# A change to a kernel

A Trainium2 kernel in raw Bass. Each change is traced through the code before it is run; then its result is given, and at the end why.

## The inputs

From the reference program:

~~~python
D_MODEL = 1024
BATCH = 1
SEQ = 1024
DEPTH = 2
GRID_W = 64
CTX_LEN = 256
N_EVEN = (DEPTH + 1) // 2
N_ODD = DEPTH // 2
D_FF = -(-(8 * D_MODEL) // (3 * 256)) * 256
NORM_EPS = 1e-6
D_HY = D_MODEL // 2
HY_ORDER = 2
HY_SHORT = 3
HY_EMB = 33
HY_BANDS = (HY_EMB - 1) // 2
HY_FILTER_ORDER = 64
HY_FAST_DECAY = 0.3
HY_SLOW_DECAY = 1.5
HY_TARGET = 1e-2
MLA_HEADS = 8
MLA_NOPE = 64
MLA_ROPE = 32
MLA_V = 64
MLA_Q_RANK = 384
MLA_KV_RANK = 256
MLA_SCALE = (MLA_NOPE + MLA_ROPE) ** -0.5
ROPE_AXIS = MLA_ROPE // 2
ROPE_BASE = 10000.0
Q_BLOCK = 128
EVEN_IN = (HY_ORDER + 1) * D_HY + MLA_Q_RANK + MLA_KV_RANK + MLA_ROPE
EVEN_MIX = D_HY + MLA_HEADS * MLA_V
D_RNN = 1280
RG_BLOCKS = 10
RG_BW = D_RNN // RG_BLOCKS
RG_CONV = 4
RG_C = 8.0
kernel_name = 'hybrid_hyena_mla_rglru_flow_block'
~~~

The reference program's inputs, by name, type and shape:

~~~text
x: float32 [1, 1024, 1024]
c: float32 [1, 1024]
ctx: float32 [1, 256, 1024]
c_ctx: float32 [1024]
ada_w: float32 [2, 1024, 6144]
ada_b: float32 [2, 6144]
norm1_g: float32 [2, 1024]
norm2_g: float32 [2, 1024]
ffn_w_in: float32 [2, 1024, 5632]
ffn_w_out: float32 [2, 2816, 1024]
ev_w_in: float32 [1, 1024, 2208]
hy_short_w: float32 [1, 3, 1536]
hy_short_b: float32 [1, 1536]
hy_w1: float32 [1, 33, 64]
hy_b1: float32 [1, 64]
hy_w2: float32 [1, 64, 64]
hy_b2: float32 [1, 64]
hy_w3: float32 [1, 64, 1024]
hy_freq: float32 [1, 64]
hy_bias: float32 [1, 2, 512]
mla_q_norm_g: float32 [1, 384]
mla_w_uq: float32 [1, 384, 768]
mla_kv_norm_g: float32 [1, 256]
mla_w_ukv: float32 [1, 256, 1024]
mla_qk_g_q: float32 [1, 96]
mla_qk_g_k: float32 [1, 96]
ev_w_out: float32 [1, 1024, 1024]
rg_w_in: float32 [1, 1024, 2560]
rg_conv_w: float32 [1, 4, 1280]
rg_conv_b: float32 [1, 1280]
rg_w_a: float32 [1, 2, 10, 128, 128]
rg_b_a: float32 [1, 2, 1280]
rg_w_x: float32 [1, 2, 10, 128, 128]
rg_b_x: float32 [1, 2, 1280]
rg_lambda: float32 [1, 2, 1280]
rg_w_out: float32 [1, 1280, 1024]
~~~

## The kernel

This version passes the check below. Parts that the changes do not touch are left out, as marked.

~~~python
import math
from contextlib import ExitStack, contextmanager
import numpy as np
import concourse.bass as bass
from concourse import mybir
F32 = mybir.dt.float32
F32R = mybir.dt.float32r
ACT = mybir.ActivationFunctionType
ALU = mybir.AluOpType
AX_X = mybir.AxisListType.X
P = 128
D = 1024
KT = D // P
LAT, CTX = 1024, 256
T = LAT + CTX
NT = T // P
# ... lines 17 to 23 left out
Q_RANK, KV_RANK, ROPE = 384, 256, 32
NOPE, VD, HEADS = 64, 64, 8
QD = NOPE + ROPE
LT = (Q_RANK + KV_RANK) // P
MLA_SCALE = QD ** -0.5
D_RNN = 1280
RT = D_RNN // P
HID_F = 64
EMB = 33
GRID_W = 64
BANK = 512
CHUNKS = {T: [(0, 512), (512, 512), (1024, 256)], LAT: [(0, 512), (512, 512)]}
N_LAT, R_LAT, M_LAT = 1536, 12, 8
N_CTX, R_CTX, M_CTX = 384, 3, 2
ORDER_LAT = [0, 6, 1, 2, 3, 4, 5]
ORDER_CTX = [0, 4]
# ... lines 40 to 52 left out
SS0 = 2000
WS = KT * P
W0 = SS0 + T
S0 = W0 + 2 * WS
X0 = S0 + 4 * WS
H0 = X0 + KT * T
R0 = H0 + 2 * KT * T
END = (229368 - BASE) // 32 * 8
ATT0 = END - 4 * T
CONSTS = {}
_at = C0
for _name, _len in (("ident", P), ("ones", P), ("mods", 2 * 96), ("coef", 4 * 32), ("gains", 4 * KT), ("ada_b", 2 * 48),
                    ("hy_w", 12 * 3), ("hy_b", 12), ("hy_bias", 8), ("mlp", 3), ("cc", 16), ("silu_c", 16),
                    ("g_lat", 5), ("rg_w", 40), ("rg_b", 10), ("rg_ba", 40), ("rg_lam", 20), ("rg_sp", 80),
# ... lines 67 to 73 stand in the diff
FFN_PAIRS = GROUPS * 3
PHASES = [Phase("ev_in", 9, 9), Phase("ev_out", 4, 4), Phase("ffn0", FFN_PAIRS, GROUPS * 6),
          Phase("rg_in", RT, 3 * RT), Phase("rg_out", KT, KT // 2), Phase("ffn1", FFN_PAIRS, GROUPS * 6)]
PH = {}
_w = _a = 0
for _p in PHASES:
    _p.w0, _p.a0, _p.last = _w, _a, _p is PHASES[-1]
    _w += _p.pairs
    _a += _p.uses
    PH[_p.name] = _p
ALL_PAIRS = _w
class Steps:
    def __init__(self, eng, sem):
        self.eng, self.sem, self.n, self.extra = eng, sem, 0, 0
# ... lines 88 to 96 left out
        before = self.n
# ... lines 98 to 102 left out
class Kernel:
    def __init__(self, nc, ctx, dram):
        self.nc, self.ctx, self.d, self.placed = nc, ctx, dram, {}
        self.bank = ctx.enter_context(nc.psum_tensor("bank", [P, 8, BANK], F32))
        self.acc = [self.bank[:, 3 * s:3 * s + 3, :].rearrange("p b n -> p (b n)") for s in range(2)]
        self.w = [self.at(f"w_raw{s}", W0 + s * WS, [P, WS]) for s in range(2)]
        self.w_hi = [self.at(f"w_hi{s}", S0 + 2 * s * WS, [P, WS], F32R) for s in range(2)]
        self.w_lo = [self.at(f"w_lo{s}", S0 + (2 * s + 1) * WS, [P, WS], F32R) for s in range(2)]
        self.x = self.at("x", X0, [P, KT, T])
        self.h_hi = self.at("h_hi", H0, [P, KT, T], F32R)
        self.h_lo = self.at("h_lo", H0 + KT * T, [P, KT, T], F32R)
        self.ss = self.at("ss", SS0, [P, T])
        self.c = c = {name: self.at("c_" + name, at, [P, n]) for name, (at, n) in CONSTS.items()}
        self.ident, self.ones, self.mods, self.coef = c["ident"], c["ones"], c["mods"], c["coef"]
        self.gains, self.ada_b, self.cc, self.silu_c = c["gains"], c["ada_b"], c["cc"], c["silu_c"]
        self.hy_w, self.hy_b, self.hy_bias, self.mlp = c["hy_w"], c["hy_b"], c["hy_bias"], c["mlp"]
        self.g_lat, self.stat, self.rstd = c["g_lat"], c["stat"], c["rstd"]
        self.rg_w, self.rg_b, self.rg_ba = c["rg_w"], c["rg_b"], c["rg_ba"]
        self.rg_lam, self.rg_sp = c["rg_lam"], c["rg_sp"]
        self.w_full = [self.sem(f"weights_landed{s}") for s in range(2)]
        self.split_hi = [self.sem(f"weights_hi{s}") for s in range(2)]
        self.split_lo = [self.sem(f"weights_lo{s}") for s in range(2)]
        self.half_done, self.hi_ready, self.h_mid = self.sem("half_done"), self.sem("hi_ready"), self.sem("h_mid")
        self.acc_full = [self.sem(f"sums_ready{s}") for s in range(2)]
        self.acc_free = [self.sem(f"sums_read{s}") for s in range(2)]
        self.stat_full, self.ms_ready, self.sd_ready = self.sem("stat_full"), self.sem("ms_ready"), self.sem("sd_ready")
        self.diag_ready, self.bc_full, self.rr_ready = self.sem("diag_ready"), self.sem("bc_full"), self.sem("rr_ready")
        self.xr_ready, self.h_ready = self.sem("xr_ready"), self.sem("h_ready")
        self.x_new, self.sq_ready, self.ss_done = self.sem("x_new"), self.sem("sq_ready"), self.sem("ss_done")
        self.sqs = 0
    def at(self, name, word, shape, dt=F32):
        key = (word, tuple(shape), str(dt))
        if key not in self.placed:
            self.placed[key] = self.nc.alloc_sbuf_tensor_at(name, shape, dt, offset=BASE + 4 * word)
        return self.placed[key]
    def sem(self, name):
        return self.ctx.enter_context(self.nc.semaphore(name))
# ... lines 140 to 151 left out
def split_hi(k, e, s, pair, sem, count):
    e.wait_ge(k.w_full[s], pair * 16 + 16)
    e.wait_ge(sem, count)
    e.activation(k.w_hi[s][:, :], k.w[s][:, :], ACT.Copy).then_inc(k.split_hi[s], 1)
# ... lines 156 to 159 left out
def product(k, e, s, out, kt, rhs, tokens, at=0, stride=P, first=True, last=True, ready=None, base=0):
    for kk in range(kt):
# ... lines 162 to 165 left out
        passes = ((k.w_hi[s], hi), (k.w_hi[s], lo), (k.w_lo[s], hi))
        for n, (w, x) in enumerate(passes):
            for c, m in CHUNKS[tokens]:
                mm = e.matmul(out[:, c:c + m], w[:, c1:c1 + P], x[:, c:c + m],
                              start=(first and kk == 0 and n == 0), stop=(last and kk == kt - 1 and n == 2))
    return mm
def item(k, e, s, pair, use, rhs, tokens, ready=None, base=0):
    e.wait_ge(k.split_lo[s], pair + 1)
    e.wait_ge(k.acc_free[s], use + 1)
    product(k, e, s, k.acc[s], KT, rhs, tokens, ready=ready, base=base).then_inc(k.acc_full[s], 1)
NORM_TILES = [NT, NT, NT, LAT // P]
class Norm:
    def __init__(self, k, n):
        self.n, self.tiles = n, NORM_TILES[n]
        self.tokens = self.tiles * P
        self.chunks = CHUNKS[self.tokens]
        self.diag = k.at(f"diag{n}", R0, [P, T])
        self.rr = k.at(f"rr{n}", R0 + T, [P, T])
        self.xr = k.at(f"xr{n}", R0 + 2 * T, [P, 2, T])
        self.diags = sum(NORM_TILES[:n])
        self.bcs = sum(len(CHUNKS[t * P]) for t in NORM_TILES[:n])
        self.h_base = n * KT
    def tensor(self, k, e):
        if k.sqs:
            e.wait_ge(k.ss_done, k.sqs)
        for j in range(self.tiles):
            mm = e.matmul(k.bank[:, 6, j:j + 1], k.ss[:, j * P:(j + 1) * P], k.ones[:, 0:1], start=True, stop=True)
        mm.then_inc(k.stat_full, 1)
# ... lines 194 to 199 left out
    def vector(self, k, e, steps):
        t = self.tiles
        e.wait_ge(k.stat_full, self.n + 1)
        e.tensor_scalar(k.stat[:, 0:t], k.bank[:, 6, 0:t], 1.0 / D, EPS, ALU.mult, ALU.add).then_inc(k.ms_ready, 1)
# ... lines 204 to 208 left out
        e.wait_ge(k.rr_ready, self.bcs + len(self.chunks))
        def low(kk):
            e.wait_ge(k.hi_ready, self.h_base + kk + 1)
            e.tensor_tensor(k.h_lo[:, kk, 0:self.tokens], self.xr[:, kk % 2, 0:self.tokens],
                            k.h_hi[:, kk, 0:self.tokens].bitcast(F32), ALU.subtract).then_inc(k.h_ready, 1)
        for kk in range(KT):
# ... lines 215 to 221 left out
    def scalar(self, k, e):
# ... lines 223 to 225 left out
        for c, (c0, m) in enumerate(self.chunks):
            e.wait_ge(k.bc_full, self.bcs + c + 1)
            e.activation(self.rr[:, c0:c0 + m], k.bank[:, 7 - c % 2, 0:m], ACT.Copy).then_inc(k.rr_ready, 1)
        for kk in range(KT):
            e.wait_ge(k.xr_ready, self.h_base + kk + 1)
            for who, (c0, c1) in enumerate(((0, LAT), (LAT, T))[:1 + (self.tokens > LAT)]):
                at = (n * 2 + who) * 2 * KT + kk
                half = self.xr[:, kk % 2, c0:c1]
# ... lines 234 to 236 left out
            e.activation(k.h_hi[:, kk, 0:self.tokens], self.xr[:, kk % 2, 0:self.tokens], ACT.Copy
                         ).then_inc(k.hi_ready, 1)
ADA_M = 3
ADA_LOADS = 2 * 48 // ADA_M
class Stream:
    def __init__(self, k):
        words = KT * ADA_M * P
        assert H0 + 30080 + ADA_M * P <= END - words and words <= 4 * WS
        self.w = [k.at(f"ada_w{s}", at, [P, KT, ADA_M * P]) for s, at in enumerate((S0, END - words))]
        self.full = [k.sem(f"ada_landed{s}") for s in range(2)]
        self.sums = [k.sem(f"ada_sums{s}") for s in range(2)]
        self.read = [k.sem(f"ada_read{s}") for s in range(2)]
        self.stored = [k.sem(f"ada_stored{s}") for s in range(2)]
        self.columns = [k.sem(f"ada_columns{s}") for s in range(2)]
        self.row = [k.at(f"ada_row{s}", H0 + 28544 + s * ADA_M * P, [P, ADA_M * P]) for s in range(2)]
        self.out = [k.bank[0:2, 4 + s, 0:ADA_M * P] for s in range(2)]
        self.turned = [k.bank[:, 4 + s, ADA_M * P:ADA_M * (P + 2)] for s in range(2)]
        self.made = self.copied = 0
    def load(self, k, e):
        for s in range(2):
            e.dma_start(self.w[s][:, :, :], k.d["ada_w"][s]).then_inc(self.full[s], 16)
        with e.Fori(0, ADA_LOADS // 2 - 1) as i:
            for s in range(2):
                e.wait_ge(self.sums[s], i + 1)
                e.dma_start(self.w[s][:, :, :], k.d["ada_w"][i * 2 + (s + 2)]).then_inc(self.full[s], 16)
    def products(self, k, e, count):
        with e.Fori(0, count) as n:
            i = n + self.made
            for s in range(2):
                e.wait_ge(self.full[s], i * 16 + 16)
                e.wait_ge(self.stored[s], i + 1)
                for kk in range(KT):
                    mm = e.matmul(self.out[s], k.silu_c[:, 2 * kk:2 * kk + 2], self.w[s][:, kk, :],
                                  start=(kk == 0), stop=(kk == KT - 1))
                mm.then_inc(self.sums[s], 1)
            for s in range(2):
                e.wait_ge(self.read[s], i + 1)
                for m in range(ADA_M):
                    tr = e.matmul(self.turned[s][:, 2 * m:2 * m + 2], self.row[s][0:2, m * P:(m + 1) * P],
                                  k.ident[0:2, 0:2], start=True, stop=True)
                tr.then_inc(self.columns[s], 1)
        self.made += count
    def copy(self, k, e, count):
        with e.Fori(0, count) as n:
            i = n + self.copied
            for s in range(2):
                e.wait_ge(self.sums[s], i + 1)
                e.activation(self.row[s][0:2, :], self.out[s], ACT.Copy).then_inc(self.read[s], 1)
# ... lines 285 to 289 left out
    def coefficients(self, k, e, steps):
# ... lines 291 to 293 left out
        bias = k.ada_b[:, :].unsqueeze(2).to_broadcast([P, 96, 2])
        steps(e.tensor_tensor(mods, mods, bias, ALU.add))
        for n in range(4):
            gain = k.gains[:, n * KT:(n + 1) * KT]
            for who in range(2):
                shift = mods[:, 24 * n:24 * n + 8, who]
                scale = mods[:, 24 * n + 8:24 * n + 16, who]
# ... lines 301 to 304 left out
def butterfly_lat(e, steps, x, y, t):
# ... lines 306 to 311 left out
    def scale(o, a, c, lag=0):
# ... lines 313 to 345 left out
SPREAD_LAT = {0: (0,), 6: (1,), 1: (2, 3), 2: (4, 5), 3: (6, 7), 4: (8, 9), 5: (10, 11)}
SPREAD_CTX = {0: (0,), 4: (2, 3)}
# ... lines 348 to 366 left out
def prologue(k):
# ... lines 368 to 392 left out
    landed, w3_landed, mm_full, arg_ready = k.sem("f_landed"), k.sem("f_w3_landed"), k.sem("f_sums"), k.sem("f_arg")
# ... lines 394 to 398 left out
    before = [sum(npos[p] for p, _ in jobs[:j]) for j in range(5)]
    with nc.Block() as block:
        @block.sync
        def _(e):
            e.dma_start(zin[0:EMB, :], d["filter_z"]).then_inc(landed, 16)
            e.dma_start(w12[0:EMB, 0:HID_F], d["hy_w1"]).then_inc(landed, 16)
            e.dma_start(w12[0:HID_F, HID_F:2 * HID_F], d["hy_w2"]).then_inc(landed, 16)
            e.dma_start(k.mlp[0:HID_F, :], d["mlp"]).then_inc(landed, 16)
# ... lines 407 to 409 left out
            e.dma_start(k.ident[:, :], d["ident"]).then_inc(ident_landed, 16)
# ... lines 411 to 419 left out
        def _(e):
            for s in range(2):
                e.sem_inc(k.acc_free[s], 1)
                e.sem_inc(k.acc_full[s], 1)
            e.wait_ge(landed, 64)
            for c, n in CHUNKS[T]:
                mm = e.matmul(k.acc[0][0:HID_F, c:c + n], w12[0:EMB, 0:HID_F], zin[0:EMB, c:c + n], start=True, stop=True)
            mm.then_inc(mm_full, 1)
# ... lines 428 to 430 left out
            for c, n in CHUNKS[T]:
                mm = e.matmul(k.acc[0][0:HID_F, c:c + n], w12[0:HID_F, HID_F:2 * HID_F], tmp[0:HID_F, c:c + n],
                              start=True, stop=True)
            mm.then_inc(mm_full, 1)
            e.wait_ge(sin_ready, 2)
            e.wait_ge(w3_landed, 16)
            for order in range(2):
# ... lines 438 to 446 left out
                for j in (2 * order, 2 * order + 1):
                    part = jobs[j][0]
                    e.wait_ge(xh_ready, j + 1)
                    residues, spread = (ORDER_LAT, SPREAD_LAT) if part == "lat" else (ORDER_CTX, SPREAD_CTX)
                    for pos, r in enumerate(residues):
# ... lines 452 to 455 left out
                        forward(e, k, tab, xh, r, spread[r], k.bank[:, b, :], k.bank[:, b + 1, :]).then_inc(spec_full, 1)
# ... lines 457 to 460 left out
        def _(e):
# ... lines 462 to 483 left out
            for order in range(2):
                for t in range(NT):
                    g = order * NT + t
                    e.wait_ge(tile_full, g + 1)
                    e.tensor_tensor(hw[:, t, :], k.bank[:, 6 + g % 2, :], win[:, t, :], ALU.mult).then_inc(hw_ready, 1)
                e.wait_ge(hw_ready, (order + 1) * NT)
# ... lines 490 to 496 left out
                e.sem_inc(xh_ready, 1)
                e.wait_ge(spec_full, before[j + 1])
                butterfly_ctx(e, steps, hw[:, M_LAT:NT], xh)
                e.sem_inc(xh_ready, 1)
# ... lines 501 to 503 left out
        def _(e):
# ... lines 505 to 508 left out
            e.activation(sp[:, 20:40], sp[:, 0:20], ACT.Exp, scale=-1.0).then_inc(acts, 1)
# ... lines 510 to 519 left out
            for j, (part, order) in enumerate(jobs):
# ... lines 521 to 524 left out
                for pos in range(npos[part]):
# ... lines 526 to 528 left out
                    e.activation(spec[:, 2 * pos:2 * pos + 2, :], k.bank[:, b:b + 2, :], ACT.Copy).then_inc(spec_read, 1)
# ... lines 530 to 536 left out
        def _(e):
            for s in range(2):
                e.sem_inc(ada.stored[s], 1)
# ... lines 540 to 546 left out
def even_in(k):
# ... lines 548 to 557 left out
    with nc.Block() as block:
# ... lines 559 to 568 left out
        def _(e):
            norm.scalar(k, e)
            split_hi(k, e, 0, w0, k.acc_full[0], 1)
            with e.Fori(0, HP) as i:
                for s in range(2):
# ... lines 574 to 576 left out
                    e.activation(uc[:, s, :], k.acc[s][:, 0:T], ACT.Identity, scale=taps[:, i * 2 + s, 1:2],
                                 bias=k.hy_b[:, bass.ds(i * 2 + s, 1)]).then_inc(centre, 1)
            for j in range(LT + 1):
# ... lines 580 to 583 left out
                if j < LT:
                    e.activation(lat[:, j, :], k.acc[s][:, 0:T], ACT.Copy).then_inc(k.acc_free[s], 1)
                else:
                    e.activation(rope[0:ROPE, :], k.acc[s][0:ROPE, 0:T], ACT.Copy).then_inc(k.acc_free[s], 1)
        @block.vector
        def _(e):
# ... lines 590 to 592 left out
            with steps.loop(HP, 6) as i:
                for s in range(2):
# ... lines 595 to 608 left out
                    e.sem_inc(done, 1)
# ... lines 610 to 612 left out
        def _(e):
            e.sem_inc(uc_free, 2)
            with e.Fori(0, HP) as i:
                for s in range(2):
# ... lines 617 to 619 left out
                    e.sem_inc(uc_free, 1)
def rotate(e, steps, x, out, cos, sin, t1, heads):
    shape = [P, heads, ROPE]
    steps(e.tensor_tensor(t1, x, cos.unsqueeze(1).to_broadcast(shape), ALU.mult))
    halves = lambda a: a.rearrange("p h (g c) -> p h g c", g=2)
    sb = halves(sin.unsqueeze(1).to_broadcast(shape))
    xv, ov = halves(x), halves(out)
    return t1, xv, sb
def latents(k):
    nc, d = k.nc, k.d
    lat = k.at("lat", R0, [P, LT, T])
# ... lines 631 to 642 stand in the diff
    at = R0 + 8000
    assert at + 5056 <= END
    qb = k.at("qb", at, [P, 2, HEADS, QD])
    kb = k.at("kb", at + 1536, [P, 2, HEADS, QD])
    sqq = k.at("sqq", at + 3072, [P, HEADS, QD])
    sqk = k.at("sqk", at + 3840, [P, HEADS, NOPE])
    sqr = k.at("sqr", at + 4352, [P, ROPE])
    krow = k.at("krow", at + 4384, [P, 1, ROPE])
    kout = k.at("kout", at + 4416, [P, 1, ROPE])
    st = k.at("st", at + 4448, [P, 8])
    ss = k.at("hs", at + 4456, [P, 32])
    rcur = k.at("rcur", at + 4488, [P, 2, P])
    t1 = k.at("rot1", S0 + 2560, [P, HEADS, ROPE])
    t2 = k.at("rot2", S0 + 2816, [P, HEADS, ROPE])
    landed, folded = k.sem("m_landed"), k.sem("m_folded")
    cur, sq_ready = [k.sem(f"m_cur{s}") for s in range(2)], k.sem("m_sq")
    sums, tr_full = k.sem("m_sums"), k.sem("m_tr")
    ms, sd, hsq, hss, hsd, vout, tok = (k.sem("m_" + n) for n in ("ms", "sd", "hsq", "hss", "hsd", "v", "tok"))
    freed = [k.sem(f"m_freed{s}") for s in range(2)]
    steps_sem = k.sem("m_steps")
    HH = HEADS // 2
    qps = lambda s: k.bank[:, 4 * s:4 * s + 2, 0:HH * QD].rearrange("p b (h c) -> p b h c", c=QD)
    kvps = lambda s: k.bank[:, 4 * s + 2:4 * s + 4, :].rearrange("p b (h c) -> p b h c", c=NOPE + VD)
    two = lambda a: a.rearrange("p (b h) c -> p b h c", b=2)
# ... lines 667 to 679 stand in the diff
                    e.tensor_copy(lcur[:, s, :, :], lat[:, :, bass.ds(i * 256 + s * P, P)]).then_inc(cur[s], 1)
                    e.tensor_copy(rcur[0:ROPE, s, :], rope[0:ROPE, bass.ds(i * 256 + s * P, P)]).then_inc(cur[s], 1)
        @block.tensor
        def _(e):
            e.wait_ge(folded, 5)
            with e.Fori(0, NT // 2) as i:
                for s in range(2):
                    e.wait_ge(freed[s], i * 2 + 2)
                    e.wait_ge(cur[s], i * 2 + 2)
                    for half in range(2):
                        for kk in range(3):
                            e.matmul(k.bank[:, 4 * s + half, 0:HH * QD], lcur[:, s, kk, :],
# ... lines 692 to 698 stand in the diff
                        c = 384 if kk < 3 else 386
                        mm = e.matmul(k.bank[:, 4 * s, c:c + 1], sqc[:, s, kk, :], k.ones[:, 0:1],
                                      start=kk in (0, 3), stop=kk in (2, 4))
                    mm.then_inc(sums, 1)
                for s in range(2):
                    e.wait_ge(tok, i * 2 + (s + 1))
                    e.wait_ge(vout, i * 2 + (s + 1))
                    for h in range(HEADS):
                        e.transpose(k.bank[0:QD, 4 * s + h // 4, (h % 4) * P:(h % 4 + 1) * P], qb[:, s, h, :], k.ident[:, :])
                    for h in range(HEADS):
                        mm = e.transpose(k.bank[0:QD, 4 * s + 2 + h // 4, (h % 4) * P:(h % 4 + 1) * P], kb[:, s, h, :],
                                         k.ident[:, :])
                    mm.then_inc(tr_full, 1)
        @block.scalar
        def _(e):
            with e.Fori(0, NT // 2) as i:
                for s in range(2):
                    e.wait_ge(cur[s], i * 2 + 2)
                    e.activation(sqc[:, s, :, :], lcur[:, s, :, :], ACT.Square).then_inc(sq_ready, 1)
                for s in range(2):
                    e.wait_ge(ms, i * 2 + (s + 1))
                    e.activation(st[:, 2:4], st[:, 0:2], ACT.Sqrt).then_inc(sd, 1)
                    e.wait_ge(hss, i * 4 + (2 * s + 1))
# ... lines 722 to 729 stand in the diff
                    e.wait_ge(tr_full, i * 2 + (s + 1))
                    e.activation(qT[0:QD, :, bass.ds(i * 256 + s * P, P)].rearrange("p (b h) c -> p b h c", b=2),
                                 k.bank[0:QD, 4 * s:4 * s + 2, :].rearrange("p b (h c) -> p b h c", c=P),
                                 ACT.Copy).then_inc(freed[s], 1)
        @block.vector
        def _(e):
# ... lines 736 to 746 stand in the diff
                    e.wait_ge(sums, i * 2 + (s + 1))
                    steps(e.tensor_scalar(st[:, 0:1], k.bank[:, 4 * s, 384:385], 1.0 / Q_RANK, EPS, ALU.mult, ALU.add))
                    e.tensor_scalar(st[:, 1:2], k.bank[:, 4 * s, 386:387], 1.0 / KV_RANK, EPS, ALU.mult, ALU.add).then_inc(ms, 1)
                    e.wait_ge(sd, i * 2 + (s + 1))
                    e.reciprocal(st[:, 4:6], st[:, 2:4]).then_inc(hss, 1)
                    e.wait_ge(hsq, i * 6 + (3 * s + 3))
                    e.wait_ge(hss, i * 4 + (2 * s + 1))
                    steps(e.tensor_reduce(ss[:, 0:8], sqq[:, :, 0:NOPE], AX_X, ALU.add), 1)
                    steps(e.tensor_reduce(ss[:, 8:16], sqk[:, :, :], AX_X, ALU.add), 2)
                    steps(e.tensor_reduce(ss[:, 16:24], sqq[:, :, NOPE:QD], AX_X, ALU.add), 3)
                    steps(e.tensor_reduce(ss[:, 24:25], sqr[:, :], AX_X, ALU.add), 2)
                    steps(e.tensor_scalar(ss[:, 0:16], ss[:, 0:16], 1.0 / NOPE, EPS, ALU.mult, ALU.add), 1)
                    e.tensor_scalar(ss[:, 16:25], ss[:, 16:25], 1.0 / ROPE, EPS, ALU.mult, ALU.add).then_inc(hss, 1)
                    e.wait_ge(hsd, i * 2 + (s + 1))
                    steps(e.reciprocal(ss[:, 0:25], ss[:, 0:25]))
                    steps(e.tensor_scalar(ss[:, 0:8], ss[:, 0:8], st[:, 4:5], None, ALU.mult), 1)
                    steps(e.tensor_scalar(ss[:, 16:24], ss[:, 16:24], st[:, 4:5], None, ALU.mult), 2)
                    steps(e.tensor_scalar(ss[:, 8:16], ss[:, 8:16], st[:, 5:6], None, ALU.mult), 2)
# ... lines 765 to 773 left out
                    for x, out, tmp1, tmp2, n in ((q[:, :, NOPE:QD], q[:, :, NOPE:QD], t1[:, :, :], t2[:, :, :], HEADS),
                                                  (krow[:, :, :], kout[:, :, :], t1[:, 0:1, :], t2[:, 0:1, :], 1)):
                        tile = i * 2 + s
                        co = cos[:, tile, :].unsqueeze(1).to_broadcast([P, n, ROPE])
                        steps(e.tensor_tensor(tmp1, x, co, ALU.mult), 1)
                        for a in range(2):
                            pick = lambda y, b: y.rearrange("p h (g c) -> p h g c", g=2)[:, :, :, 8 * b:8 * b + 8]
                            si = sin[:, tile, :].rearrange("p (g c) -> p g c", g=2)[:, :, 8 * a:8 * a + 8]
                            steps(e.tensor_tensor(pick(tmp2, a), pick(x, 1 - a),
                                                  si.unsqueeze(1).to_broadcast([P, n, 2, 8]), ALU.mult), 2 - 2 * a)
                        steps(e.tensor_tensor(out, tmp1, tmp2, ALU.add))
                    e.tensor_copy(kk_[:, :, NOPE:QD], kout[:, :, :].to_broadcast([P, HEADS, ROPE])).then_inc(tok, 1)
                for s in range(2):
                    e.wait_ge(tr_full, i * 2 + (s + 1))
                    e.tensor_copy(kT[0:QD, :, bass.ds(i * 256 + s * P, P)].rearrange("p (b h) c -> p b h c", b=2),
                                  k.bank[0:QD, 4 * s + 2:4 * s + 4, :].rearrange("p b (h c) -> p b h c", c=P)
                                  ).then_inc(freed[s], 1)
def attention(k):
# ... lines 792 to 938 stand in the diff
    xh = [k.at(f"h_xh{h}", at + h * 14 * CH, [P, 14, CH]) for h in range(2)]
    yr = [k.at(f"h_yr{h}", at + h * 14 * CH, [P, 2, 1536]) for h in range(2)]
    ys = [k.at(f"h_ys{h}", at + 7168 + h * 14 * CH, [P, 14, CH]) for h in range(2)]
    spec = k.at("h_spec", at + 14336, [P, 14, D_HY])
    gate = k.at("h_gate", at + 21504, [P, CT, T])
    zt = [k.at(f"h_zt{h}", at + 26624 + h * M_LAT * CH, [P, M_LAT, CH]) for h in range(2)]
    cv = [k.at(f"h_cv{h}", at + 26624 + h * M_LAT * CH, [P, 2, LAT]) for h in range(2)]
    z = k.at("h_z", R0, [P, CT, T])
    ti = k.at("h_ti", R0 + 5120, [P, TAB])
    assert R0 + 5120 + TAB <= ATT0 and at + 30720 == R0
    tf = k.at("h_tf", S0, [P, TAB])
    t = [k.at(f"h_t{n}", S0 + TAB + n * CH, [P, CH]) for n in range(4)]
    g_tmp = [k.at(f"h_bt{h}", at + 7168 + h * 14 * CH, [P, 10, CH]) for h in range(2)]
    i_tmp = [k.at(f"h_it{h}", at + 7168 + h * 14 * CH, [P, 14 * CH]) for h in range(2)]
    landed, spec_in, gate_in = k.sem("y_landed"), k.sem("y_spec_in"), k.sem("y_gate_in")
# ... lines 954 to 957 left out
    spread = {"lat": SPREAD_LAT, "ctx": SPREAD_CTX}
# ... lines 959 to 967 left out
    sums = lambda h: k.bank[:, 4 * h:4 * h + 3, :].rearrange("p b n -> p (b n)")
    with nc.Block() as block:
        @block.sync
        def _(e):
            e.dma_start(z[:, :, :], d["u"][0:CT].rearrange("m p t -> p m t")).then_inc(landed, 16)
            e.dma_start(tf[:, :], d["tab_f"]).then_inc(landed, 16)
            e.dma_start(ti[:, :], d["tab_i"]).then_inc(landed, 16)
# ... lines 975 to 984 left out
        def _(e):
            e.wait_ge(landed, 48)
            for pair in pairs:
                for j, part, order, h in pair:
# ... lines 989 to 991 left out
                    for m in range(blocks[part]):
                        for c in range(2):
                            tok = tok0[part] + m * P
                            tr = e.transpose(k.bank[:, 4 * h + m // 2, m % 2 * CH + c * P:m % 2 * CH + (c + 1) * P],
                                             z[:, 2 * h + c, tok:tok + P], k.ident[:, :])
                        if m % 2:
                            tr.then_inc(zt_full, 1)
# ... lines 999 to 1006 left out
                for j, part, order, h in pair:
                    e.wait_ge(sp_read, pb[j + 1])
                    for c in range(2):
# ... lines 1010 to 1012 left out
                        for pos, r in enumerate(resid[part]):
                            o = yo[part][r]
                            mm = inverse(e, ti, ys[h], r, pos, c, out[:, o:o + (P if r in (0, 6) else 2 * P)])
                        mm.then_inc(yr_full, 1)
        @block.scalar
        def _(e):
            for pair in pairs:
                for j, part, order, h in pair:
                    for m in range(0, blocks[part], 2):
                        e.wait_ge(zt_full, (zb[j] + m) // 2 + 1)
                        e.activation(zt[h][:, m:m + 2, :].rearrange("p m c -> p (m c)"), k.bank[:, 4 * h + m // 2, :],
                                     ACT.Copy).then_inc(zt_read, 1)
                for j, part, order, h in pair:
                    for c in range(2):
                        e.wait_ge(yr_full, 2 * j + c + 1)
                        e.activation(yr[h][:, c, 0:width[part]], sums(h)[:, 0:width[part]], ACT.Copy).then_inc(yr_read, 1)
        @block.vector
        def _(e):
# ... lines 1031 to 1102 left out
            for pair in pairs:
                for j, part, order, h in pair:
# ... lines 1105 to 1109 left out
                    e.sem_inc(xh_ready, 1)
# ... lines 1111 to 1146 left out
def even_out(k):
# ... lines 1148 to 1152 left out
    attT = k.at("attT", ATT0, [P, 4, T])
# ... lines 1154 to 1156 left out
    with nc.Block() as block:
# ... lines 1158 to 1168 left out
        def _(e):
            split_hi(k, e, 0, w0, k.acc_full[0], a0 + 1)
            for kk in range(KT):
                e.activation(k.h_hi[:, kk, :], source(kk), ACT.Copy).then_inc(z_hi, 1)
# ... lines 1173 to 1193 left out
def ffn(k, layer):
# ... lines 1195 to 1208 left out
    half = KT // 2
    in_at = lambda g: (g * 3 + (w0 - 1), g * 6 + (a0 - 4))
    out_at = lambda g: (g * 3 + (w0 + 4), g * 6 + (a0 + 4))
    end = GROUPS - 1
# ... lines 1213 to 1304 left out
def rg_lru(k):
# ... lines 1306 to 1319 left out
    bias = k.rg_ba[:, :].rearrange("p (n g) -> p n g", g=4)
    exp_scale = k.rg_sp[:, 0:20].rearrange("p (n g) -> p n g", g=2)
    tanh_scale = k.rg_sp[:, 60:80].rearrange("p (n g) -> p n g", g=2)
    with nc.Block() as block:
# ... lines 1324 to 1334 left out
        def _(e):
            norm.tensor(k, e)
            with e.Fori(0, RT) as i:
# ... lines 1338 to 1341 left out
                for g in range(4):
                    s = g % 2
                    e.wait_ge(k.acc_free[s], i * 3 + (a0 + 2 + g // 2))
                    for c, n in CHUNKS[T]:
                        mm = e.matmul(k.acc[s][:, c:c + n], gw[:, g, :], xc[:, c:c + n], start=True, stop=True)
                    mm.then_inc(k.acc_full[s], 1)
        @block.scalar
        def _(e):
# ... lines 1350 to 1353 left out
            def branches(i):
                e.wait_ge(k.acc_full[0], full(i * 3 + a0))
                e.activation(xc[:, :], k.acc[0][:, 0:T], ACT.Identity, scale=taps[:, i, 2:3],
                             bias=k.rg_b[:, bass.ds(i, 1)]).then_inc(centre, 1)
# ... lines 1358 to 1442 left out
def rg_out(k):
# ... lines 1444 to 1453 left out
    half = RT // 2
# ... lines 1455 to 1528 left out
def _filter_constants():
    zs, wins = [], []
    for length, n in ((LAT, N_LAT), (CTX, N_CTX)):
        kk = np.arange(length, dtype=np.float32)
# ... lines 1533 to 1536 left out
        half = length // 2
# ... lines 1538 to 1542 left out
def _rope_tables():
    row = np.repeat(np.arange(LAT // GRID_W, dtype=np.float32), GRID_W)
    col = np.tile(np.arange(GRID_W, dtype=np.float32), LAT // GRID_W)
    inv = (np.float32(10000.0) ** (-np.arange(0, 16, 2, dtype=np.float32) / np.float32(16))).astype(np.float32)
    cos, sin = np.ones((T, ROPE), np.float32), np.zeros((T, ROPE), np.float32)
# ... lines 1548 to 1554 left out
def _tiles(w, m=P):
    kk, mm = w.shape
# ... lines 1557 to 1567 left out
def layout(inp):
# ... lines 1569 to 1579 left out
    ri = a["rg_w_in"][0].reshape(KT, P, 2, RT, P)
    ri = ri[:, :, ::-1].transpose(3, 2, 1, 0, 4).reshape(RT, 2, P, WS)
# ... lines 1582 to 1610 left out
def build(nc, arrays):
    dram = {n: nc.dram_tensor("in_" + n, v.shape, mybir.dt.from_np(v.dtype), kind="ExternalInput").ap()
            for n, v in arrays.items()}
    dram["u"] = nc.dram_tensor("u_scratch", (12, P, T), F32, kind="Internal").ap()
    dram["x_kept"] = nc.dram_tensor("x_kept", (P, KT, LAT), F32, kind="Internal").ap()
    dram["spec_lat"] = nc.dram_tensor("spec_lat", (2, P, 14, D_HY), F32, kind="Internal").ap()
    dram["spec_ctx"] = nc.dram_tensor("spec_ctx", (2, P, 4, D_HY), F32, kind="Internal").ap()
    dram["out"] = nc.dram_tensor("out_0", (P, KT, LAT), F32, kind="ExternalOutput").ap()
# ... lines 1619 to 1628 left out
~~~

## The check

Each version is built for the chip and then run in the instruction-level simulator with its race detector on. The run must end, and the outputs must be finite and agree with the reference within bounds. A version can fail by a data race, a semaphore race, a deadlock, NaN or inf, wrong values, a read of memory that it has not written, or a refusal by the build. The simulator fills memory that was never written with NaN and refuses most reads of bytes that still belong to an earlier tile.

## Change 1, to the kernel above

~~~diff
--- before.py
+++ after.py
@@ -67,7 +67,10 @@
                     ("stat", 16), ("rstd", 16)):
     CONSTS[_name] = (_at, _len)
     _at += -(-_len // 8) * 8
-assert _at <= SS0
+assert _at + 320 <= SS0
+COS0 = _at
+V0 = X0 + 20480
+WQ0 = V0 + NT * 4 * 192
 class Phase:
     def __init__(self, name, pairs, uses):
         self.name, self.pairs, self.uses = name, pairs, uses
@@ -631,12 +634,13 @@
     rope = k.at("rope", R0 + 6400, [P, T])
     kT = k.at("kT", X0, [P, HEADS, T])
     qT = k.at("qT", X0 + 10240, [P, HEADS, T])
-    v = k.at("v", X0 + 20480, [P, NT, HEADS * VD])
-    wq = k.at("wq", X0 + 25600, [P, 3, HEADS * QD])
-    wkv = k.at("wkv", X0 + 27904, [P, 2, 1024])
-    gq = k.at("gq", X0 + 29952, [P, QD])
-    gk = k.at("gk", X0 + 30048, [P, QD])
-    cos = k.at("cos", X0 + 30144, [P, NT, ROPE])
+    v = k.at("v", V0, [P, NT, 4, 3, VD])
+    wq = k.at("wq", WQ0, [P, 3, HEADS * QD])
+    wkv = [k.at(f"wkv{n}", at, [P, 1024]) for n, at in enumerate((S0 + 3072, SS0))]
+    gq = k.at("gq", WQ0 + 2304, [P, QD])
+    gk = k.at("gk", WQ0 + 2400, [P, QD])
+    assert WQ0 + 2496 <= R0
+    cos = k.at("cos", COS0, [P, NT, ROPE])
     sin = k.at("sin", R0 + 7680, [P, NT, ROPE])
     lcur = k.at("lcur", S0, [P, 2, LT, P])
     sqc = k.at("sqc", S0 + 1280, [P, 2, LT, P])
@@ -667,13 +671,16 @@
     with nc.Block() as block:
         @block.sync
         def _(e):
-            for t, name in ((wq, "w_uq"), (wkv, "w_ukv"), (cos, "cos"), (sin, "sin")):
+            for t, name in ((wq, "w_uq"), (cos, "cos"), (sin, "sin")):
                 e.dma_start(t[:, :, :], d[name]).then_inc(landed, 16)
+            for kk in range(2):
+                e.dma_start(wkv[kk][:, :], d["w_ukv"][:, kk, :]).then_inc(landed, 16)
             e.dma_start(gq[:, :], d["gq"]).then_inc(landed, 16)
             e.dma_start(gk[:, :], d["gk"]).then_inc(landed, 16)
-            e.wait_ge(landed, 96)
+            e.wait_ge(landed, 112)
         @block.gpsimd
         def _(e):
+            e.memset(v[:, :, :, 1, :], 1.0)
             with e.Fori(0, NT // 2) as i:
                 for s in range(2):
                     e.wait_ge(freed[s], i * 2 + 2)
@@ -692,7 +699,7 @@
                                      wq[:, kk, half * HH * QD:(half + 1) * HH * QD], start=(kk == 0), stop=(kk == 2))
                         for kk in range(2):
                             e.matmul(k.bank[:, 4 * s + 2 + half, :], lcur[:, s, 3 + kk, :],
-                                     wkv[:, kk, half * 512:(half + 1) * 512], start=(kk == 0), stop=(kk == 1))
+                                     wkv[kk][:, half * 512:(half + 1) * 512], start=(kk == 0), stop=(kk == 1))
                     e.transpose(k.bank[:, 4 * s + 1, 384:384 + ROPE], rcur[0:ROPE, s, :], k.ident[0:ROPE, 0:ROPE])
                     e.wait_ge(sq_ready, i * 2 + (s + 1))
                     for kk in range(LT):
@@ -722,8 +729,9 @@
                     e.activation(two(sqq[:, :, :]), qps(s), ACT.Square, scale=st[:, 4:5]).then_inc(hsq, 1)
                     e.activation(two(sqk[:, :, :]), kvps(s)[:, :, :, 0:NOPE], ACT.Square, scale=st[:, 5:6]).then_inc(hsq, 1)
                     e.activation(sqr[:, :], k.bank[:, 4 * s + 1, 384:384 + ROPE], ACT.Square).then_inc(hsq, 1)
-                    e.activation(v[:, i * 2 + s, :].rearrange("p (b h c) -> p b h c", b=2, c=VD), kvps(s)[:, :, :, NOPE:],
-                                 ACT.Copy, scale=st[:, 5:6]).then_inc(vout, 1)
+                    heads = k.bank[:, 4 * s + 2:4 * s + 4, :].rearrange("p b (h e c) -> p (b h) e c", e=2, c=NOPE + VD)
+                    e.activation(v[:, i * 2 + s, :, ::2, :], heads[:, :, :, NOPE:], ACT.Copy, scale=st[:, 5:6]
+                                 ).then_inc(vout, 1)
                     e.wait_ge(hss, i * 4 + (2 * s + 2))
                     e.activation(ss[:, 0:25], ss[:, 0:25], ACT.Sqrt).then_inc(hsd, 1)
                 for s in range(2):
@@ -736,11 +744,11 @@
             for s in range(2):
                 e.sem_inc(freed[s], 2)
             steps = Steps(e, steps_sem)
-            e.wait_ge(landed, 96)
+            e.wait_ge(landed, 112)
             for kk in range(3):
                 e.tensor_scalar(wq[:, kk, :], wq[:, kk, :], k.g_lat[:, kk:kk + 1], None, ALU.mult).then_inc(folded, 1)
             for kk in range(2):
-                e.tensor_scalar(wkv[:, kk, :], wkv[:, kk, :], k.g_lat[:, 3 + kk:4 + kk], None, ALU.mult).then_inc(folded, 1)
+                e.tensor_scalar(wkv[kk][:, :], wkv[kk][:, :], k.g_lat[:, 3 + kk:4 + kk], None, ALU.mult).then_inc(folded, 1)
             with steps.loop(NT // 2, 48) as i:
                 for s in range(2):
                     q, kk_, kr = qb[:, s, :, :], kb[:, s, :, :], k.bank[:, 4 * s + 1, 384:384 + ROPE]
@@ -792,147 +800,159 @@
     nc = k.nc
     kT = k.at("kT", X0, [P, HEADS, T])
     qT = k.at("qT", X0 + 10240, [P, HEADS, T])
-    v = k.at("v", X0 + 20480, [P, NT, HEADS * VD])
-    att = k.at("att_tok", X0 + 25600, [P, NT, HEADS * VD])
-    assert X0 + 30720 == R0 and R0 + 7712 <= ATT0
-    p = k.at("probs", R0, [P, 2, T])
-    pT = k.at("probsT", R0 + 2560, [P, 2, NT, P])
-    qcur = k.at("qcur", R0 + 5120, [P, 2, T])
-    mx = k.at("mx", R0 + 7680, [P, 2])
-    ng = k.at("ng", R0 + 7688, [P, 2])
-    rs = k.at("rs", R0 + 7696, [P, 2])
-    ri = k.at("ri", R0 + 7704, [P, 2])
+    v = k.at("v", V0, [P, NT, 4, 3, VD])
+    at = WQ0
+    k_hi, k_lo, q_hi, q_lo = ([k.at(f"a_{name}{n}", at + (4 * n + m) * T, [P, T], F32R) for n in range(2)]
+                              for m, name in enumerate(("khi", "klo", "qhi", "qlo")))
+    assert at + 8 * T <= ATT0
+    pT = k.at("probsT", S0, [P, 4, BANK])
+    ri = k.at("a_ri", S0 + 4 * BANK, [P, 2, BANK])
+    mx = k.at("a_mx", S0 + 6 * BANK, [P, 2, 16])
     attT = k.at("attT", ATT0, [P, 4, T])
-    q_ready, s_full, mx_ready, p_ready = k.sem("a_q"), k.sem("a_scores"), k.sem("a_max"), k.sem("a_p")
-    t_full, t_read, pv_full, pv_out = k.sem("a_t"), k.sem("a_t_read"), k.sem("a_pv"), k.sem("a_out")
-    max_made, inverse_ready = k.sem("a_max_made"), k.sem("a_inverse")
-    aT_full, aT_read = k.sem("a_aT"), k.sem("a_aT_read")
-    N = 2 * NT
-    TURNS = HEADS // 2
-    kinds = [(hp, j, NT, 0) if j < LAT // P else (hp, j, CTX // P, LAT) for hp in range(2) for j in range(NT)]
-    groups = lambda keys: [(g, min(4, keys - g)) for g in range(0, keys, 4)]
-    G = [sum(len(groups(kind[2])) for kind in kinds[:n]) for n in range(N + 1)]
-    assert N % 2 == 0 and G[N] % 2 == 0
-    class Turn:
-        def __init__(self, i):
-            self.i = i
-        def kind(self, n):
-            return kinds[n % N]
-        def head(self, n):
-            return self.i * 2 + (kinds[n % N][0] + 2 * (n // N))
-        def step(self, n):
-            return self.i * N + n
-        def group(self, n):
-            return self.i * G[N] + (G[n % N] + n // N * G[N])
-    def turns(e, body):
-        with e.Fori(0, TURNS - 1) as i:
-            body(Turn(i), False)
-        body(Turn(TURNS - 1), True)
-    flat = lambda n: k.acc[n % 2]
+    hi_ready, lo_ready, edges = k.sem("a_hi"), k.sem("a_lo"), k.sem("a_edges")
+    s_full, mx_done, m_full, m_row = k.sem("a_scores"), k.sem("a_max"), k.sem("a_max_spread"), k.sem("a_max_row")
+    st_full, p_ready, pv_done, ri_ready, att_done = (k.sem("a_" + n) for n in ("st", "p", "pv", "ri", "att"))
+    KEYS = [(kt, 0, 512, 0) for kt in range(NT)] + [(kt, 512, 512, 1) for kt in range(NT)]
+    KEYS += [(kt, LAT, CTX, 2) for kt in (8, 9)]
+    UNITS = len(KEYS)
+    LAST = {9: 0, 19: 1, 21: 2}
+    MAX_AT = [3, 4, 5, 7, 8, 12, 13, 15, 16, 17]
+    SPREAD_AT = [6, 9, 14, 17, 20]
+    EARLY, AHEAD = 4, 3
+    total = HEADS * UNITS
+    ROWS = (2, 4, 5)
     with nc.Block() as block:
         @block.gpsimd
         def _(e):
-            for h in range(2):
-                e.tensor_copy(qcur[0:QD, h, :], qT[0:QD, h, :]).then_inc(q_ready, 1)
-            with e.Fori(0, TURNS - 1) as i:
-                for hp in range(2):
-                    e.wait_ge(s_full, i * N + (hp * NT + NT))
-                    e.tensor_copy(qcur[0:QD, hp, :], qT[0:QD, i * 2 + (hp + 2), :]).then_inc(q_ready, 1)
+            for n in range(2):
+                e.memset(k_hi[n][96:97, :], 1.0).then_inc(edges, 1)
+                e.memset(k_lo[n][96:97, :], 0.0).then_inc(edges, 1)
+                e.memset(q_lo[n][96:97, :], 0.0).then_inc(edges, 1)
+            for h in range(HEADS):
+                if h >= 2:
+                    e.wait_ge(st_full, (h - 1) * UNITS)
+                e.tensor_copy(k_hi[h % 2][0:QD, :], kT[0:QD, h, :]).then_inc(hi_ready, 1)
+                e.tensor_copy(q_hi[h % 2][0:QD, :], qT[0:QD, h, :]).then_inc(hi_ready, 1)
         @block.tensor
         def _(e):
-            e.sem_inc(pv_out, 2)
-            e.sem_inc(t_read, 2)
-            def scores(t, n, chunks):
-                hp, j, keys, k0 = t.kind(n)
-                if j == 0 and chunks[0] == 0:
-                    e.wait_ge(q_ready, t.head(n) + 1)
-                for c in chunks:
-                    m = min(BANK, keys * P - c * BANK)
-                    if m <= 0:
-                        continue
-                    mm = e.matmul(k.bank[:, 3 * (n % 2) + c, 0:m], qcur[0:QD, hp, j * P:(j + 1) * P],
-                                  kT[0:QD, t.head(n), k0 + c * BANK:k0 + c * BANK + m], start=True, stop=True)
-                    if c == (keys * P - 1) // BANK:
-                        mm.then_inc(s_full, 1)
-            def body(t, ends):
-                for n in range(N):
-                    hp, j, keys, k0 = t.kind(n)
-                    ahead = n + 2 < N or not ends
-                    e.wait_ge(p_ready, t.step(n) + 1)
-                    for g, (g0, m) in enumerate(groups(keys)):
-                        e.wait_ge(t_read, t.group(n) + (g + 1))
-                        if g < 2:
-                            e.wait_ge(pv_out, t.step(n) + (g + 1))
-                        for kt in range(g0, g0 + m):
-                            tr = e.transpose(k.bank[:, 6 + (G[n] + g) % 2, (kt - g0) * P:(kt - g0 + 1) * P],
-                                             p[:, n % 2, kt * P:(kt + 1) * P], k.ident[:, :])
-                        tr.then_inc(t_full, 1)
-                        if ahead:
-                            scores(t, n + 2, [g] if g < len(groups(keys)) - 1 else list(range(g, 3)))
-                    e.wait_ge(t_read, t.group(n) + (len(groups(keys)) + 2))
-                    for kt in range(keys):
-                        mm = e.matmul(k.bank[:, 6 + (G[n + 1] - 1) % 2, 256:256 + VD], pT[:, n % 2, kt, :],
-                                      v[:, k0 // P + kt, bass.ds(t.head(n) * VD, VD)],
-                                      start=(kt == 0), stop=(kt == keys - 1))
-                    mm.then_inc(pv_full, 1)
-            scores(Turn(0), 0, [0, 1, 2])
-            scores(Turn(0), 1, [0, 1, 2])
-            turns(e, body)
-            e.wait_ge(pv_out, 2 + N * TURNS)
-            for t in range(NT):
-                if t >= 8:
-                    e.wait_ge(aT_read, t - 7)
-                for f in range(4):
-                    tr = e.transpose(k.bank[:, t % 8, f * P:(f + 1) * P], att[:, t, f * P:(f + 1) * P], k.ident[:, :])
-                tr.then_inc(aT_full, 1)
+            def scores(h, j):
+                e.wait_ge(hi_ready, 2 * h + 2)
+                if h * NT + j:
+                    e.wait_ge(mx_done, h * NT + j)
+                q = q_hi[h % 2][0:QD, j * P:(j + 1) * P]
+                for c, m in CHUNKS[T] if j < 8 else [(LAT, CTX)]:
+                    out = c if j < 8 else 0
+                    mm = e.matmul(k.acc[0][:, out:out + m], q, k_hi[h % 2][0:QD, c:c + m], start=True, stop=True)
+                mm.then_inc(s_full, 1)
+            def spread(h, p):
+                e.wait_ge(mx_done, h * NT + 2 * p + 2)
+                if h * 5 + p:
+                    e.wait_ge(m_row, h * 5 + p)
+                for n in range(2):
+                    j = 2 * p + n
+                    mm = e.matmul(k.bank[:, 2, 256 + n * P:256 + (n + 1) * P], mx[:, h % 2, j:j + 1].to_broadcast([P, P]),
+                                  k.ident[:, :], start=True, stop=True)
+                mm.then_inc(m_full, 1)
+            def transposed(u):
+                h, (kt, q0, m, c) = u // UNITS, KEYS[u % UNITS]
+                e.wait_ge(lo_ready, 2 * h + 2)
+                e.wait_ge(m_row, h * 5 + ROWS[c])
+                if u >= 3:
+                    e.wait_ge(p_ready, u - 2)
+                n = h % 2
+                passes = ((k_hi, q_hi), (k_hi, q_lo), (k_lo, q_hi))
+                for i, (a, b) in enumerate(passes):
+                    mm = e.matmul(k.bank[:, 3 + u % 3, 0:m], a[n][0:QD + 1, kt * P:(kt + 1) * P], b[n][0:QD + 1, q0:q0 + m],
+                                  start=(i == 0), stop=(i == 2))
+                mm.then_inc(st_full, 1)
+            def values(u):
+                h, (kt, q0, m, c) = u // UNITS, KEYS[u % UNITS]
+                chunk, first = 3 * h + c, u % UNITS in (0, 10, 20)
+                if first and chunk >= 2:
+                    e.wait_ge(att_done, chunk - 1)
+                e.wait_ge(p_ready, u + 1)
+                both = v[:, kt, h // 2, h % 2:h % 2 + 2, :].rearrange("p a c -> p (a c)")
+                e.matmul(k.bank[:, 6 + chunk % 2, 0:m], both, pT[:, u % 4, 0:m], start=first, stop=u % UNITS in LAST
+                         ).then_inc(pv_done, 1)
+            e.wait_ge(edges, 6)
+            for j in range(EARLY):
+                scores(0, j)
+            spread(0, 0)
+            spread(0, 1)
+            for u in range(AHEAD):
+                transposed(u)
+            for u in range(total):
+                h, at = u // UNITS, u % UNITS
+                if u + AHEAD < total:
+                    transposed(u + AHEAD)
+                if u < 3:
+                    for j in (EARLY + 2 * u, EARLY + 2 * u + 1):
+                        scores(0, j)
+                if 1 <= u <= 3:
+                    spread(0, u + 1)
+                if h + 1 < HEADS and at in MAX_AT:
+                    scores(h + 1, MAX_AT.index(at))
+                if h + 1 < HEADS and at in SPREAD_AT:
+                    spread(h + 1, SPREAD_AT.index(at))
+                values(u)
         @block.vector
         def _(e):
-            def maximum(t, n):
-                keys = t.kind(n)[2]
-                e.wait_ge(s_full, t.step(n) + 1)
-                e.reduce_max(mx[:, n % 2:n % 2 + 1], flat(n)[:, 0:keys * P], AX_X).then_inc(max_made, 1)
-                e.wait_ge(max_made, t.step(n) + 1)
-                e.tensor_scalar(ng[:, n % 2:n % 2 + 1], mx[:, n % 2:n % 2 + 1], -MLA_SCALE, None,
-                                ALU.mult).then_inc(mx_ready, 1)
-            def body(t, ends):
-                for n in range(N):
-                    hp, j, keys, k0 = t.kind(n)
-                    if n + 2 < N or not ends:
-                        maximum(t, n + 2)
-                    e.wait_ge(p_ready, t.step(n) + 1)
-                    e.reciprocal(ri[:, n % 2:n % 2 + 1], rs[:, n % 2:n % 2 + 1]).then_inc(inverse_ready, 1)
-                    e.wait_ge(inverse_ready, t.step(n) + 3)
-                    e.wait_ge(pv_full, t.step(n) + 1)
-                    e.tensor_scalar(att[:, j, bass.ds(t.head(n) * VD, VD)], k.bank[:, 6 + (G[n + 1] - 1) % 2, 256:256 + VD],
-                                    ri[:, n % 2:n % 2 + 1], None, ALU.mult).then_inc(pv_out, 1)
-            e.sem_inc(inverse_ready, 2)
-            maximum(Turn(0), 0)
-            maximum(Turn(0), 1)
-            turns(e, body)
+            def low(h):
+                e.wait_ge(hi_ready, 2 * h + 1)
+                e.tensor_tensor(k_lo[h % 2][0:QD, :], kT[0:QD, h, :], k_hi[h % 2][0:QD, :].bitcast(F32), ALU.subtract
+                                ).then_inc(lo_ready, 1)
+                e.wait_ge(hi_ready, 2 * h + 2)
+                e.tensor_tensor(q_lo[h % 2][0:QD, :], qT[0:QD, h, :], q_hi[h % 2][0:QD, :].bitcast(F32), ALU.subtract
+                                ).then_inc(lo_ready, 1)
+            def maximum(h, j):
+                e.wait_ge(s_full, h * NT + j + 1)
+                e.reduce_max(mx[:, h % 2, j:j + 1], k.acc[0][:, 0:T if j < 8 else CTX], AX_X).then_inc(mx_done, 1)
+            def normalise(u):
+                h, (kt, q0, m, c) = u // UNITS, KEYS[u % UNITS]
+                chunk = 3 * h + c
+                own = slice(64 * (h % 2), 64 * (h % 2) + 64)
+                sums = slice(64 - 64 * (h % 2), 128 - 64 * (h % 2))
+                out = k.bank[:, 6 + chunk % 2, 0:m]
+                e.wait_ge(pv_done, u + 1)
+                e.reciprocal(ri[own, chunk % 2, 0:m], out[sums]).then_inc(ri_ready, 1)
+                e.wait_ge(ri_ready, chunk + 1)
+                e.tensor_tensor(attT[own, h // 2, q0:q0 + m], out[own], ri[own, chunk % 2, 0:m], ALU.mult
+                                ).then_inc(att_done, 1)
+            low(0)
+            for j in range(NT):
+                maximum(0, j)
+            for h in range(HEADS):
+                if h + 1 < HEADS:
+                    low(h + 1)
+                    for j in range(5):
+                        maximum(h + 1, j)
+                normalise(h * UNITS + 9)
+                if h + 1 < HEADS:
+                    for j in range(5, NT):
+                        maximum(h + 1, j)
+                normalise(h * UNITS + 19)
+                normalise(h * UNITS + 21)
         @block.scalar
         def _(e):
-            def exps(t, n):
-                keys = t.kind(n)[2]
-                e.wait_ge(mx_ready, t.step(n) + 1)
-                e.wait_ge(inverse_ready, t.step(n) + 1)
-                e.activation(p[:, n % 2, 0:keys * P], flat(n)[:, 0:keys * P], ACT.Exp, bias=ng[:, n % 2:n % 2 + 1],
-                             scale=MLA_SCALE, accum_out=rs[:, n % 2:n % 2 + 1]).then_inc(p_ready, 1)
-            def body(t, ends):
-                for n in range(N):
-                    keys = t.kind(n)[2]
-                    if n + 1 < N or not ends:
-                        exps(t, n + 1)
-                    e.wait_ge(pv_out, t.step(n) + 1)
-                    for g, (g0, m) in enumerate(groups(keys)):
-                        e.wait_ge(t_full, t.group(n) + (g + 1))
-                        e.activation(pT[:, n % 2, g0:g0 + m, :].rearrange("p a b -> p (a b)"),
-                                     k.bank[:, 6 + (G[n] + g) % 2, 0:m * P], ACT.Copy).then_inc(t_read, 1)
-            exps(Turn(0), 0)
-            turns(e, body)
-            for t in range(NT):
-                e.wait_ge(aT_full, t + 1)
-                e.activation(attT[:, :, t * P:(t + 1) * P], k.bank[:, t % 8, :].rearrange("p (f c) -> p f c", c=P),
-                             ACT.Copy).then_inc(aT_read, 1)
+            def row(h, p):
+                e.wait_ge(m_full, h * 5 + p + 1)
+                e.activation(q_hi[h % 2][96:97, 256 * p:256 * (p + 1)], k.bank[96:97, 2, 256:512], ACT.Copy, scale=-1.0
+                             ).then_inc(m_row, 1)
+            def exps(u):
+                kt, q0, m, c = KEYS[u % UNITS]
+                e.wait_ge(st_full, u + 1)
+                if u >= 4:
+                    e.wait_ge(pv_done, u - 3)
+                e.activation(pT[:, u % 4, 0:m], k.bank[:, 3 + u % 3, 0:m], ACT.Exp, scale=MLA_SCALE).then_inc(p_ready, 1)
+            row(0, 0)
+            row(0, 1)
+            for u in range(total):
+                h, at = u // UNITS, u % UNITS
+                exps(u)
+                if 1 <= u <= 3:
+                    row(0, u + 1)
+                if h + 1 < HEADS and at in SPREAD_AT:
+                    row(h + 1, SPREAD_AT.index(at))
 def hyena(k):
     nc, d = k.nc, k.d
     at, CH = X0, D_HY // 2
~~~

### Trace

1. The diff, hunk by hunk.
   - Constants: `COS0`, `V0`, `WQ0`, with the assertion `_at + 320 <= SS0`.
   - `latents` buffers: `v` becomes `[P, NT, 4, 3, VD]`, `wkv` is split in two (at `S0 + 3072` and `SS0`), and `wq`, `gq`, `gk`, `cos` move.
   - `latents` sync and gpsimd: seven loads with a target of 112, and a memset of `v` slot 1.
   - `latents` tensor, scalar, vector: `wkv[kk]` indexing and a strided store into `v`.
   - `attention`: all queues are rewritten. Scores go to banks 0-2, the spread of maxima to bank 2 columns 256-511, transposed scores to banks 3-5, values to banks 6-7. Most semaphores are new.

2. Space. `v` takes 10·768 = 7680 words, so `WQ0` = X0+28160. `gk` ends at +2496, which is X0+30656, below R0 = X0+30720. `wkv0` spans S0+3072 to S0+4096. It starts where `t2` ends (2816+256) and stops at the end of the 4·WS area. `wkv1` takes 1024 of the 1280 words at SS0. `cos` takes 320 words, which the assertion covers. In attention, 8·T = 10240 from `WQ0` ends at R0+7680, below the old asserted R0+7712. `ri` and `mx` end at S0+3104. These fit.

3. Load count: three loads in the loop, two for `wkv`, then `gq` and `gk` make 7·16 = 112. Both waits say 112, and `folded` still rises 3+2 = 5. The loads and folds agree.

4. Values layout. Do odd heads land correctly? `heads` views pair (b h), parity e. The store uses `::2`, which is slots 0 and 2, and slot 1 holds ones. For h even, slots 0 and 1 give values in rows 0-63 and sums in 64-127. For h odd, slots 1 and 2 give sums in 0-63 and values in 64-127. `own` and `sums` in `normalise` match, and each Vector instruction there has one PSUM input. `v` is fully written before the attention block begins.

5. Row 96 of the operands. `k_hi[96]` = 1, `k_lo[96]` = 0, `q_lo[96]` = 0, and `q_hi[96]` gets −max from `row`. The three passes over 97 rows therefore add −max exactly once. The memsets are six increments, matched by `e.wait_ge(edges, 6)`. `ROWS` = (2, 4, 5) asks for rows covering 512, 1024 and 1280 queries at 256 each. The spread matmul with `mx` broadcast against `ident` gives max[n] on every partition, 96 included. The mathematics holds.

6. Buffer reuse. For h = 2, gpsimd waits `st_full` ≥ 22, which means all of head 0's transposed products are complete. Head 0's score products precede the last of them, and matmuls complete in program order. `transposed(3)` waits `p_ready` ≥ 1, so `exps(0)` has read bank 3. `exps(4)` waits `pv_done` ≥ 1 before rewriting `pT` slot 0. `values` of chunk 2 waits `att_done` ≥ 1, so chunk 0 has been read from bank 6. The last unit is 175, and `transposed` stops there through `u + AHEAD < total`. These rings close.

7. Can it hang? Vector makes maxima 0-4 of head h+1 before `normalise(9)`. Tensor's spread at 9 needs maxima 0-3, and the value product of unit 9 comes straight after it. The score product at 12 needs five maxima, already made. Maxima 5-9 come before `normalise(19)`, and the scores end at 17. At start, `spread(0, 1)` waits `m_row` ≥ 1, which Scalar's `row(0, 0)` gives after `m_full` ≥ 1. No cycle appears.

8. Bank 2 has two users: the third score chunk (columns 0-255, read by `reduce_max`) and the spread (columns 256-511, read by `row`). Does Scalar's `row` ever meet a score write? For head h+1, the spread is at 6 and the next score product is at 7. Before it, `transposed(u + 3)` at 7 waits `p_ready` ≥ u+1, which includes unit 7's exponentials. Those follow the row on Scalar's FIFO queue. For head 0, the first `transposed` waits `m_row` ≥ 2 before scores 4. That side closes.

9. Does the spread write meet a maximum still reading bank 2? Tensor's opening order is scores(0,0), (0,1), (0,2), (0,3), then `spread(0, 0)`.
   - `scores(0, 3)` waits `mx_done` ≥ 3, writes banks 0-2 and raises `s_full` to 4.
   - Vector's `maximum(0, 3)` then starts: `k.acc[0][:, 0:T if j < 8 else CTX]`, 1280 columns, bank 2 included.
   - `spread(0, 0)` waits `mx_done` ≥ 0·10+0+2 = 2, already met at 3. The `m_row` wait is skipped because h·5+p = 0.

   Nothing makes Tensor wait for `mx_done` ≥ 4, so it writes bank 2 columns 256-511 on all 128 partitions while Vector may be reading columns 0-255 of that bank.

10. Do the disjoint columns save it? The Trainium skill's page "PSUM — Partial Sum Buffer" says a TensorE write and a VectorE read on one bank and quadrant at once collide even at disjoint columns, and that nothing arbitrates. The spread covers all four quadrants, so no quadrant separates them.

11. Is the opening the only place? `spread(0, 1)` waits `mx_done` ≥ 4 and four scores are out, so it is ordered. At u = 1, scores 6 and 7 are issued, then `spread(0, 2)` waits only 6 while maximum 7 may run. In the middle, at 6 of head h: scores 0, 1, 2 of head h+1 are out (at 3, 4, 5), and the spread waits for two maxima. Maximum 2 is open. At 9, score 4 is out and the wait is for four. At 14, score 6 is out and the wait is for six. At 17, the later scores are j = 8 and 9, which use bank 0 only, so that one is clean. The last trip, h = 6 preparing head 7, repeats this. The gap recurs in every head.

12. A related pair: `row(0, 0)` on Scalar reads bank 2 at partition 96 after `m_full` ≥ 1, while `maximum(0, 3)` may still read bank 2. The same page counts reads by two engines as a collision. No wait joins `row` to `mx_done` beyond what the spread had.

13. Weighing. Space, counts, value layout, ring reuse and progress all close. The open fault is in bank 2: the spread waits only for the maxima it uses, not for the newest score tile Vector is still reading. At the opening, the spread follows the score product with its waits already met, just as the 1280-column reduction is released, so the overlap is expected on the first pass. The bytes differ, so values would look right. The failure forecast is an unordered pair of accesses in one PSUM bank.

Verdict before the run: it fails with a data race (chance of passing: 22 in 100).

### Result

The version was refused by the build.

~~~text
AssertionError: memset: ap has dtype dt.float32r, which MEMSET cannot write (the compiler back end fails NEFF generation with NCC_IXCG864, an ISA check); memset a float32 bitcast of the access pattern instead, ap.bitcast(dt.float32), which fills it with the constant's float32 bits (a float32r matmul truncates the low 12 mantissa bits of whatever the tile holds)
  line 1639, in build: program(nc, dram)
  line 1528, in program: attention(k)
  line 825, in attention: @block.gpsimd
  line 828, in _: e.memset(k_hi[n][96:97, :], 1.0).then_inc(edges, 1)
~~~

## Trying a fix

The message says that MEMSET cannot write `float32r`. It names `k_hi[n][96:97, :]`, the first Pool instruction of `attention`. Change 1 allocates all eight operand tiles as `F32R`, so the next two memsets, on `k_lo` and `q_lo`, carry the same slip. The trace's step 5 checked the values of row 96 but not the dtype. A repair can write the same bits through a float32 view. 1.0 and 0.0 have empty low mantissa bits, so a float32r product takes them exactly.

The build stopped before Tensor's queue, so steps 9 to 12 remain untested. Their collision in bank 2 is mended too: `spread` has to wait for the maximum of every score product issued so far, counted in `issued`, not only for `2 * p + 2` of them.

~~~diff
--- before.py
+++ after.py
@@ -826,7 +826,7 @@
         def _(e):
             for n in range(2):
-                e.memset(k_hi[n][96:97, :], 1.0).then_inc(edges, 1)
-                e.memset(k_lo[n][96:97, :], 0.0).then_inc(edges, 1)
-                e.memset(q_lo[n][96:97, :], 0.0).then_inc(edges, 1)
+                e.memset(k_hi[n][96:97, :].bitcast(F32), 1.0).then_inc(edges, 1)
+                e.memset(k_lo[n][96:97, :].bitcast(F32), 0.0).then_inc(edges, 1)
+                e.memset(q_lo[n][96:97, :].bitcast(F32), 0.0).then_inc(edges, 1)
             for h in range(HEADS):
                 if h >= 2:
@@ -836,5 +836,7 @@
         @block.tensor
         def _(e):
+            issued = []
             def scores(h, j):
+                issued.append(j)
                 e.wait_ge(hi_ready, 2 * h + 2)
                 if h * NT + j:
@@ -846,5 +848,5 @@
                 mm.then_inc(s_full, 1)
             def spread(h, p):
-                e.wait_ge(mx_done, h * NT + 2 * p + 2)
+                e.wait_ge(mx_done, len(issued))
                 if h * 5 + p:
                     e.wait_ge(m_row, h * 5 + p)
~~~

The bitcast leaves address and bits alone and gives MEMSET a dtype it can write; `edges` still reaches 6. The longer waits ask for 4, 4, 8, 10, 10 maxima in head 0, and for 3, 5, 7, 10, 10 more in each later head. Vector makes each without needing the spread that waits, so no cycle arises. The risk is that the queues after Pool's were never built: a refused access pattern or another race may follow. Chance of passing: 70 in 100.

The patched version failed with a data race.

~~~text
PsumBankConflict: PSUM bank conflict (core 0): Activation READ(bank) and the earlier PE WRITE(bank) both use PSUM bank 2, partitions 96-127, and nothing orders them: the earlier instruction is PE instruction #2130 and engine Activation is only synchronized with PE instructions through #2127. Two engines may not access one 2048-byte PSUM bank within the same 32-partition quadrant at the same time, reads included and whether or not their bytes overlap (here partitions 0-127 on PE and 96-96 on Activation): the bank is one single-ported RAM per partition and the hardware does not arbitrate. On trn2 the NEFF runs to completion and NRT reports TRAINIUM_NC_ERROR_TYPE_PSUM_COLLISION (NRT_EXEC_COMPLETED_WITH_ERR, code 1004), a colliding read can return corrupted data and a colliding Activation or DVE write is mostly dropped; measured for every pairing of a PE write, an Activation read or write and a DVE read or write in one block, clean across quadrants and across banks. Order the two with a semaphore wait, or put them on different banks. (neuron-cc's scheduler fences such pairs, in a pass co
~~~

### A second try, on top of the first

The run shows that the memset refusal is gone and another fault that it hid now shows. The message, cut at its end, sets Activation's read of partition 96 in bank 2, which only `row` makes, against PE write #2130, with PE known through #2127. At u = 3 Tensor issues `spread(0, 4)` and, as 3 is in `MAX_AT`, then `scores(1, 0)`. Counting matmuls, #2127 fits the spread's last one, and #2128 to #2130 the score chunks in banks 0, 1 and 2. `scores(1, 0)` waits only for `hi_ready` and `mx_done`, so it can overtake `row(0, 4)`. Step 8 closed head 0 too early. A repair can make a later head's scores wait for the five rows of each head before it; `scores` is the place, since Tensor makes the write.

~~~diff
--- before.py
+++ after.py
@@ -839,4 +839,6 @@
             def scores(h, j):
                 issued.append(j)
+                if h:
+                    e.wait_ge(m_row, h * 5)
                 e.wait_ge(hi_ready, 2 * h + 2)
                 if h * NT + j:
~~~

`scores(1, 0)` now waits for `m_row` 5, which `row(0, 4)` gives after `exps(3)`. That exponential needs only unit 3's product, issued at step 0, so no cycle arises. From head 2 on the rows counted come from `at` = 20 of the preceding trip, long issued. The other row reads are followed by an exponential that Tensor awaits before its next score write. What remains is a fault in values or in the 64-partition normalisation, still unseen. Chance of passing: 80 in 100.

The patched version passed the check.

The run confirms the bitcast and the two new waits together, and the check found no fault in the values or in the 64-partition normalisation, which the second try had left open; the patched version was not run on a chip. The last patch cures the fault: `scores(1, 0)` can no longer pass `row(0, 4)`. Only that product needs the wait, so a guard `h == 1 and j == 0` would serve; in the other cases it asks for rows already ordered. The longer wait on `mx_done` was never tested alone; it also holds `spread` at p = 3 behind maxima 8 and 9, which read bank 0 only and need no order with it.

## Why change 1 failed

MEMSET cannot write float32r; the rule comes from the builder's message. The lines kept in print show no `memset` on an `F32R` tile before the change. The second fault falls under the PSUM page's rule in step 10, which covers Scalar's reads as well: queue order alone does not hold Tensor's next write behind them. Before the change, `row` did not exist, and Scalar read a score tile only after `mx_ready`.

On a chip. The build refuses this version, so no program exists and nothing reaches a chip.

The trace in hindsight. Step 5 went wrong. It took the row values "1", "0" and "0" and counted "six increments", but never set the dtype of the destination beside the instruction. The printed list ends in `F32R`, and `low` in the same diff writes `.bitcast(F32)` when it reads such a tile. Both showed that the `memset` lines write a float32r tile.

Steps 9 to 12 name a fault in bank 2 that by the printed waits is real, but no run tested it: the build stopped first, and the first try had already mended it. The verdict's data race was therefore not what the check met first. Step 13's "The bytes differ, so values would look right" does not hold on a chip: by the message after the first try, a colliding read can return corrupted data whether or not the bytes overlap.

Step 8 closed too early for head 0, and the run after the first try showed it. The step followed the waits only as far as scores 4. Its method, to look for an exponential awaited between a row and the next score write, finds none at u = 3, where `spread(0, u + 1)` and the `MAX_AT` entry 3 fall in the same unit.

To carry over. When a change adds a `memset` on a tile placed as `F32R`, check the dtype of the access pattern against what that instruction may write, and look for a float32 bitcast, before counting its semaphores. When two schedules share a PSUM bank, also walk the units where the opening's list and the steady list meet.
